# Finer interleaving of the stick-breaking attention steps with the layer-1 projection matmuls

A Trainium2 kernel in Tile, reviewed for correctness before it was run.

## The reference

~~~python
import jax, jax.numpy as jnp
from jax import lax
import numpy as np
D_MODEL = 1024
BATCH = 1
SEQ = 512
DEPTH = 2
CHUNK = 64
EPS = 1e-6
POOL_WINDOWS = (2, 4, 8, 16)
POOL_GROUP = D_MODEL // 4
POOL_WIDTH = 4 * POOL_GROUP
SGU_LEN = 128
SGU_HEAD_DIM = 128
SGU_WIDTH = D_MODEL
SGU_HEADS = SGU_WIDTH // SGU_HEAD_DIM
GLA_HEADS = 4
GLA_KW = D_MODEL // 2
GLA_VW = D_MODEL
GLA_DK = GLA_KW // GLA_HEADS
GLA_DV = GLA_VW // GLA_HEADS
GLA_RANK = 16
GLA_TAU = 16.0
SB_HEAD_DIM = 128
SB_WIDTH = D_MODEL
SB_HEADS = SB_WIDTH // SB_HEAD_DIM
SB_QBLOCK = 128
EVEN_SIZES = (POOL_WIDTH, SGU_WIDTH, SGU_WIDTH, POOL_WIDTH + SGU_WIDTH)
ODD_SIZES = (GLA_KW, GLA_KW, GLA_VW, GLA_RANK, SB_WIDTH, SB_WIDTH, SB_WIDTH, GLA_VW + SB_WIDTH)
EVEN_IN = sum(EVEN_SIZES)
ODD_IN = sum(ODD_SIZES)
EVEN_MIX = POOL_WIDTH + SGU_WIDTH
ODD_MIX = GLA_VW + SB_WIDTH
N_EVEN = (DEPTH + 1) // 2
N_ODD = DEPTH // 2
kernel_name = "hybrid_pool_sgu_gla_stickbreak_adaln"
def _split(t, sizes):
    idx = [int(i) for i in np.cumsum(sizes)[:-1]]
    return jnp.split(t, idx, axis=-1)
def rmsnorm(x, g):
    xf = x.astype(jnp.float32)
    y = xf * lax.rsqrt(jnp.mean(xf * xf, axis=-1, keepdims=True) + EPS)
    return (y * g.astype(jnp.float32)).astype(x.dtype)
def ada_modulate(x, c, norm_g, ada_w, ada_b):
    ada = jax.nn.silu(c) @ ada_w + ada_b
    shift, scale, gate = jnp.split(ada, 3, axis=-1)
    h = rmsnorm(x, norm_g) * (1.0 + scale[:, None, :]) + shift[:, None, :]
    return h, gate[:, None, :]
def pool_mixer(a, pool_w, pool_scale):
    B_, S, _ = a.shape
    af = a.astype(jnp.float32)
    cs = jnp.concatenate([jnp.zeros_like(af[:, :1]), jnp.cumsum(af, axis=1)], axis=1)
    t = np.arange(S)
    outs = []
    for g, w in enumerate(POOL_WINDOWS):
        sl = slice(g * POOL_GROUP, (g + 1) * POOL_GROUP)
        start = np.maximum(t + 1 - w, 0)
        count = jnp.asarray((t + 1 - start).astype(np.float32))
        win_sum = cs[:, 1:, sl] - cs[:, start, sl]
        outs.append(win_sum / count[None, :, None] - af[..., sl])
    p = jnp.stack(outs, axis=2).astype(a.dtype)
    y = jnp.einsum('bsgc,gcd->bsgd', p, pool_w).reshape(B_, S, POOL_WIDTH)
    return y * pool_scale
def spatial_gating(u, v, norm_g, w_s, b_s):
    B_, S, _ = u.shape
    n = S // SGU_LEN
    vh = rmsnorm(v, norm_g).reshape(B_, n, SGU_LEN, SGU_HEADS, SGU_HEAD_DIM)
    mask = jnp.tril(jnp.ones((SGU_LEN, SGU_LEN), dtype=bool))
    w = jnp.where(mask[None], w_s, jnp.zeros_like(w_s))
    z = jnp.einsum('hts,bnshd->bnthd', w, vh) + b_s.T[None, None, :, :, None]
    return u * z.reshape(B_, S, SGU_WIDTH)
def gla(q, k, v, log_a):
    B_, S = q.shape[:2]
    n = S // CHUNK
    r = lambda t: t.astype(jnp.float32).reshape(B_, n, CHUNK, *t.shape[2:])
    qf = r(q) * (GLA_DK ** -0.5)
    kf, vf, la = r(k), r(v), r(log_a)
    bcum = jnp.cumsum(la, axis=2)
    b_last = bcum[:, :, -1]
    q_dec = qf * jnp.exp(bcum)
    k_inv = kf * jnp.exp(-bcum)
    k_end = kf * jnp.exp(b_last[:, :, None] - bcum)
    mask = jnp.tril(jnp.ones((CHUNK, CHUNK), dtype=bool))
    att = jnp.einsum('bnthk,bnshk->bnhts', q_dec, k_inv)
    att = jnp.where(mask, att, 0.0)
    o_intra = jnp.einsum('bnhts,bnshv->bnthv', att, vf)
    def step(state, xs):
        qd, ke, vc, bl = xs
        o = jnp.einsum('bthk,bhkv->bthv', qd, state)
        state = jnp.exp(bl)[..., None] * state + jnp.einsum('bshk,bshv->bhkv', ke, vc)
        return state, o
    s0 = jnp.zeros((B_, GLA_HEADS, GLA_DK, GLA_DV), jnp.float32)
    xs = (jnp.moveaxis(q_dec, 1, 0), jnp.moveaxis(k_end, 1, 0), jnp.moveaxis(vf, 1, 0), jnp.moveaxis(b_last, 1, 0))
    _, o_inter = lax.scan(step, s0, xs)
    o = o_intra + jnp.moveaxis(o_inter, 0, 1)
    return o.reshape(B_, S, GLA_HEADS, GLA_DV).astype(v.dtype)
def stick_breaking(q, k, v):
    B_, S, H, Dh = q.shape
    scale = Dh ** -0.5
    outs = []
    for i in range(S // SB_QBLOCK):
        q0, q1 = i * SB_QBLOCK, (i + 1) * SB_QBLOCK
        z = jnp.einsum('bthd,bshd->bhts', q[:, q0:q1], k[:, :q1]).astype(jnp.float32) * scale
        strict = np.arange(q1)[None, :] < np.arange(q0, q1)[:, None]
        log_beta = jax.nn.log_sigmoid(z)
        log_1m = jnp.where(strict, jax.nn.log_sigmoid(-z), 0.0)
        after = lax.cumsum(log_1m, axis=3, reverse=True) - log_1m
        w = jnp.where(strict, jnp.exp(log_beta + after), 0.0)
        outs.append(jnp.einsum('bhts,bshd->bthd', w.astype(v.dtype), v[:, :q1]))
    return jnp.concatenate(outs, axis=1)
def even_layer(x, c, norm_g, ada_w, ada_b, in_w, pool_w, pool_scale, sgu_norm_g, sgu_w, sgu_b, out_w):
    h, gate_res = ada_modulate(x, c, norm_g, ada_w, ada_b)
    a, u, v, gate = _split(h @ in_w, EVEN_SIZES)
    ya = pool_mixer(a, pool_w, pool_scale)
    yb = spatial_gating(u, v, sgu_norm_g, sgu_w, sgu_b)
    y = jnp.concatenate([ya, yb], axis=-1) * jax.nn.silu(gate)
    return x + gate_res * (y @ out_w)
def odd_layer(x, c, norm_g, ada_w, ada_b, in_w, gate_w, gate_b, gla_norm_g, out_w):
    B_, S, _ = x.shape
    h, gate_res = ada_modulate(x, c, norm_g, ada_w, ada_b)
    gq, gk, gv, glr, sq, sk, sv, gate = _split(h @ in_w, ODD_SIZES)
    log_a = jax.nn.log_sigmoid((glr @ gate_w + gate_b).astype(jnp.float32)) / GLA_TAU
    hd = lambda t, n, d: t.reshape(B_, S, n, d)
    yc = gla(hd(gq, GLA_HEADS, GLA_DK), hd(gk, GLA_HEADS, GLA_DK), hd(gv, GLA_HEADS, GLA_DV),
             hd(log_a, GLA_HEADS, GLA_DK))
    yc = rmsnorm(yc, gla_norm_g).reshape(B_, S, GLA_VW)
    yd = stick_breaking(hd(sq, SB_HEADS, SB_HEAD_DIM), hd(sk, SB_HEADS, SB_HEAD_DIM),
                        hd(sv, SB_HEADS, SB_HEAD_DIM)).reshape(B_, S, SB_WIDTH)
    y = jnp.concatenate([yc, yd], axis=-1) * jax.nn.silu(gate)
    return x + gate_res * (y @ out_w)
def setup_inputs(seed: int = 0) -> dict:
    key = jax.random.key(seed)
    ks = jax.random.split(key, 20)
    nrm = lambda k, shape, s: jax.random.normal(k, shape, jnp.float32) * s
    return {
        "x": nrm(ks[0], (BATCH, SEQ, D_MODEL), 1.0),
        "c": nrm(ks[1], (BATCH, D_MODEL), 1.0),
        "ada_w": nrm(ks[2], (DEPTH, D_MODEL, 3 * D_MODEL), 0.5 * D_MODEL ** -0.5),
        "ada_b": nrm(ks[3], (DEPTH, 3 * D_MODEL), 0.02),
        "norm_g": 1.0 + nrm(ks[4], (DEPTH, D_MODEL), 0.05),
        "even_in_w": nrm(ks[5], (N_EVEN, D_MODEL, EVEN_IN), D_MODEL ** -0.5),
        "pool_w": nrm(ks[6], (N_EVEN, 4, POOL_GROUP, POOL_GROUP), POOL_GROUP ** -0.5),
        "pool_scale": 1.0 + nrm(ks[7], (N_EVEN, POOL_WIDTH), 0.1),
        "sgu_norm_g": 1.0 + nrm(ks[8], (N_EVEN, SGU_WIDTH), 0.05),
        "sgu_w": nrm(ks[9], (N_EVEN, SGU_HEADS, SGU_LEN, SGU_LEN), SGU_LEN ** -0.5),
        "sgu_b": 1.0 + nrm(ks[10], (N_EVEN, SGU_HEADS, SGU_LEN), 0.1),
        "even_out_w": nrm(ks[11], (N_EVEN, EVEN_MIX, D_MODEL), EVEN_MIX ** -0.5),
        "odd_in_w": nrm(ks[12], (N_ODD, D_MODEL, ODD_IN), D_MODEL ** -0.5),
        "gla_gate_w": nrm(ks[13], (N_ODD, GLA_RANK, GLA_KW), GLA_RANK ** -0.5),
        "gla_gate_b": nrm(ks[14], (N_ODD, GLA_KW), 0.1),
        "gla_norm_g": 1.0 + nrm(ks[15], (N_ODD, GLA_HEADS, GLA_DV), 0.05),
        "odd_out_w": nrm(ks[16], (N_ODD, ODD_MIX, D_MODEL), ODD_MIX ** -0.5),
        "final_g": 1.0 + nrm(ks[17], (D_MODEL,), 0.05),
    }
def reference(x, c, ada_w, ada_b, norm_g, even_in_w, pool_w, pool_scale, sgu_norm_g, sgu_w, sgu_b,
              even_out_w, odd_in_w, gla_gate_w, gla_gate_b, gla_norm_g, odd_out_w, final_g):
    for i in range(DEPTH):
        j = i // 2
        if i % 2 == 0:
            x = even_layer(x, c, norm_g[i], ada_w[i], ada_b[i], even_in_w[j], pool_w[j], pool_scale[j],
                           sgu_norm_g[j], sgu_w[j], sgu_b[j], even_out_w[j])
        else:
            x = odd_layer(x, c, norm_g[i], ada_w[i], ada_b[i], odd_in_w[j], gla_gate_w[j], gla_gate_b[j],
                          gla_norm_g[j], odd_out_w[j])
    return rmsnorm(x, final_g)
_drawn_inputs = setup_inputs
def setup_inputs(seed=0):
    import zlib
    import numpy as np
    out = dict(_drawn_inputs(seed))
    spreads = {}
    factors = {'pool_scale': 4.38,
     'sgu_norm_g': 8.0,
     'sgu_b': 3.662,
     'gla_gate_b': 8.0,
     'gla_norm_g': 8.0}
    for name, (base, spread) in spreads.items():
        noise = np.random.default_rng([zlib.crc32(name.encode()), seed]).standard_normal(out[name].shape)
        drawn = base * np.exp(spread * noise) if base else spread * noise
        out[name] = __import__('jax').numpy.asarray(drawn.astype(out[name].dtype))
    for name, factor in factors.items():
        out[name] = (out[name] * factor).astype(out[name].dtype)
    return out
~~~

## The kernel before

This version passed the check below.

~~~python
from contextlib import ExitStack
import numpy as np
import concourse.bass as bass
import concourse.tile as tile
from concourse import mybir
from concourse._compat import with_exitstack
F32 = mybir.dt.float32
F32R = mybir.dt.float32r
AF = mybir.ActivationFunctionType
ALU = mybir.AluOpType
PSUM = bass.MemoryType.PSUM
D = 1024
S = 512
P = 128
KT = D // P
TB = S // P
EPS = 1e-6
WINDOWS = (2, 4, 8, 16)
GLA_DK = 128
SB_DH = 128
C_NG = (0, 8)
C_AB = (16, 40)
C_PS = 64
C_SG = 72
C_GB = 80
C_GG = 84
N_COLS = 92
Y_ORDER = (tuple(range(8, 16)) + (6, 7, 4, 5, 2, 3, 0, 1), tuple(range(16)))
def pack_inputs(i):
    f = lambda a: np.ascontiguousarray(np.asarray(a))
    col = lambda a: np.asarray(a).reshape(-1, P).T
    def t_tiles(w, c0):
        k = w.shape[0] // (2 * P)
        return w[:, c0:c0 + 512].reshape(k, 2, P, 512).transpose(0, 2, 1, 3).reshape(k, P, 1024)
    def c_tiles(w, c0):
        k = w.shape[0] // (4 * P)
        return w[:, c0:c0 + 256].reshape(k, 4, P, 256).transpose(0, 2, 1, 3).reshape(k, P, 1024)
    ng, ab = np.asarray(i["norm_g"]), np.asarray(i["ada_b"])
    cols = np.concatenate(
        [col(ng[0]), col(ng[1]), col(ab[0]), col(ab[1]), col(i["pool_scale"]), col(i["sgu_norm_g"]),
         col(i["gla_gate_b"]), col(i["gla_norm_g"])], axis=1)
    w0 = np.asarray(i["even_in_w"])[0]
    w1 = np.asarray(i["odd_in_w"])[0]
    o0 = np.asarray(i["even_out_w"])[0].reshape(16, P, D)[list(Y_ORDER[0])].reshape(16 * P, D)
    o1 = np.asarray(i["odd_out_w"])[0].reshape(16, P, D)[list(Y_ORDER[1])].reshape(16 * P, D)
    g0 = 3072
    first = np.concatenate([w0[:, 2048:2560], w0[:, g0 + 1024:g0 + 1280]], axis=1).reshape(KT, P, 768)
    s0 = [t_tiles(w0, 2560)]
    for c in range(4):
        if c:
            s0.append(c_tiles(w0, g0 + 1024 + 256 * c))
        s0.append(c_tiles(w0, 1024 + 256 * c))
    for c in (3, 2, 1, 0):
        s0 += [c_tiles(w0, 256 * c), c_tiles(w0, g0 + 256 * c)]
    g1 = 5136
    s1 = [t_tiles(w1, 1024), t_tiles(w1, 1536)]
    for c in range(2):
        s1 += [c_tiles(w1, 512 + 256 * c), c_tiles(w1, 256 * c)]
    s1 += [t_tiles(w1, 4112), t_tiles(w1, 4624)]
    for c in range(4):
        s1 += [c_tiles(w1, 2064 + 256 * c), c_tiles(w1, 3088 + 256 * c), c_tiles(w1, g1 + 256 * c)]
    s1 += [c_tiles(w1, g1 + 256 * c) for c in range(4, 8)]
    return {
        "x": f(np.asarray(i["x"])[0]),
        "c": f(i["c"]),
        "cols": f(cols),
        "adaT": f(np.asarray(i["ada_w"]).transpose(0, 2, 1).reshape(48, P, D)),
        "wfirst": f(first),
        "w0": f(np.concatenate(s0)),
        "wo0": f(np.concatenate([t_tiles(o0, 0), t_tiles(o0, 512)])),
        "w1": f(np.concatenate(s1)),
        "wo1": f(np.concatenate([t_tiles(o1, 0), t_tiles(o1, 512)])),
        "wglr": f(w1[:, 2048:2064].reshape(KT, P, 16).transpose(1, 0, 2).reshape(P, KT * 16)),
        "poolw": f(np.asarray(i["pool_w"])[0].reshape(4, 2, P, 256).transpose(0, 2, 1, 3).reshape(4, P, 512)),
        "sguw": f(np.asarray(i["sgu_w"])[0].transpose(2, 0, 1).reshape(P, 1024)),
        "sgub": f(np.asarray(i["sgu_b"])[0].reshape(1, 1024)),
        "gatew": f(np.asarray(i["gla_gate_w"])[0]),
        "fg": f(np.asarray(i["final_g"]).reshape(1, D)),
    }
@with_exitstack
def trunk(ctx: ExitStack, tc: tile.TileContext, d, out):
    nc = tc.nc
    V, A, G, T = nc.vector, nc.scalar, nc.gpsimd, nc.tensor
    const = ctx.enter_context(tc.tile_pool(name="const", bufs=1))
    pool = ctx.enter_context(tc.tile_pool(name="work", bufs=1))
    psum = ctx.enter_context(tc.tile_pool(name="psum", bufs=1, space=PSUM))
    uid = [0]
    def nm(s):
        uid[0] += 1
        return f"{s}_{uid[0]}"
    def slot(tag, dt=F32):
        return pool.tile([P, 512], dt, name=nm(tag), tag=tag, bufs=BUFS[tag])
    def big(n):
        return pool.tile([P, D], F32, name=nm(n), tag="big", bufs=BUFS["big"])
    def sm(n="m", w=1):
        return pool.tile([P, w], F32, name=nm(n), tag="sm", bufs=16)
    def bank(tag="mm"):
        return psum.tile([P, 512], F32, name=nm(tag), tag=tag, bufs=MM_BUFS if tag == "mm" else 8 - MM_BUFS)
    ident = const.tile([P, P], F32, name="ident")
    G.memset(ident, 1.0)
    G.affine_select(out=ident, in_=ident, pattern=[[1, P]], compare_op=ALU.is_equal, fill=0.0, base=0,
                    channel_multiplier=-1)
    ones = const.tile([P, P], F32, name="ones")
    G.memset(ones, 1.0)
    ones_r = const.tile([P, P], F32R, name="ones_r")
    eps_c = const.tile([P, 1], F32, name="eps_c")
    G.memset(eps_c, EPS)
    one_c = const.tile([P, 1], F32, name="one_c")
    G.memset(one_c, 1.0)
    mhalf = const.tile([P, 1], F32, name="mhalf")
    G.memset(mhalf, -0.5)
    rcnt = const.tile([P, 16], F32, name="rcnt")
    for t in range(16):
        G.memset(rcnt[:, t:t + 1], float(np.float32(1.0) / np.float32(t + 1)))
    cols = const.tile([P, N_COLS], F32, name="cols")
    sc = big("sc")
    junk = const.tile([P, 512], mybir.dt.bfloat16, name="junk")
    c_row = big("c_row")
    nc.sync.dma_start(out=c_row[0:1], in_=d["c"])
    x = [const.tile([P, D], F32, name=f"x{t}") for t in range(TB)]
    for t in range(TB):
        nc.sync.dma_start(out=x[t], in_=d["x"][t * P:(t + 1) * P, :])
    nc.sync.dma_start(out=cols, in_=d["cols"])
    A.activation(out=c_row[0:1], in_=c_row[0:1], func=AF.Silu)
    for n in range(2):
        c = slice(n * 512, (n + 1) * 512)
        ps = bank("aux")
        T.matmul(ps, ones[0:1], c_row[0:1, c], start=True, stop=True)
        V.tensor_copy(out=sc[:, c], in_=ps)
    ada = const.tile([P, 48], F32, name="ada")
    gcol = const.tile([P, 16], F32, name="gcol")
    ss = const.tile([P, 32], F32, name="ss")
    const.tile([P, 24], F32, name="pad")
    h_hi = [const.tile([P, S], F32R, name=f"hhi{k}") for k in range(KT)]
    h_lo = [const.tile([P, S], F32R, name=f"hlo{k}") for k in range(KT)]
    def raw(src, w=1024):
        t = pool.tile([P, 1024], F32, name=nm("raw"), tag="raw", bufs=BUFS["raw"])
        nc.sync.dma_start(out=t[:, :w], in_=src)
        return t
    def ada_block(l, b):
        n = 24 * l + b
        t = raw(d["adaT"][n])
        V.tensor_tensor_reduce(out=t, in0=t, in1=sc, scale=1.0, scalar=cols[:, C_AB[l] + b:C_AB[l] + b + 1],
                               op0=ALU.mult, op1=ALU.add, accum_out=ada[:, n:n + 1])
        if 8 <= b < 16:
            k = b - 8
            V.scalar_tensor_tensor(out=gcol[:, 8 * l + k:8 * l + k + 1], in0=ada[:, n:n + 1], scalar=1.0,
                                   in1=cols[:, C_NG[l] + k:C_NG[l] + k + 1], op0=ALU.add, op1=ALU.mult)
    def split_w(t, w=1024):
        hi = pool.tile([P, 1024], F32R, name=nm("whi"), tag="whi", bufs=BUFS["w"])
        lo = pool.tile([P, 1024], F32R, name=nm("wlo"), tag="wlo", bufs=BUFS["w"])
        A.activation(out=hi[:, :w], in_=t[:, :w], func=AF.Copy)
        V.tensor_tensor(out=lo[:, :w], in0=t[:, :w], in1=hi.bitcast(F32)[:, :w], op=ALU.subtract)
        return hi, lo
    def split_into(hi, lo, src):
        A.activation(out=hi, in_=src, func=AF.Copy)
        V.tensor_tensor(out=lo, in0=src, in1=hi.bitcast(F32), op=ALU.subtract)
    def split_s(src, w=512, tag="r"):
        hi, lo = slot(tag, F32R), slot(tag, F32R)
        split_into(hi[:, :w], lo[:, :w], src)
        return hi, lo
    def mm3(o, lh, ll, rh, rl, start, stop):
        T.matmul(o, lh, rh, start=start, stop=False)
        T.matmul(o, lh, rl, start=False, stop=False)
        T.matmul(o, ll, rh, start=False, stop=stop)
    fill = []
    def fillers(n):
        for _ in range(min(n, len(fill))):
            fill.pop(0)()
    def stream(src, ahead=0):
        n, ready = [0], []
        def nxt():
            while len(ready) <= ahead and n[0] < src.shape[0]:
                ready.append(split_w(raw(src[n[0]])))
                n[0] += 1
            return ready.pop(0)
        def deepen(k):
            nonlocal ahead
            ahead = k
        nxt.deepen = deepen
        return nxt
    def c_unit(nxt, evac, between=lambda: None, mid=lambda: None):
        ps = [bank(), bank()]
        for kp in range(2):
            hi, lo = nxt()
            for j in range(2):
                for i in range(4):
                    k = 4 * kp + i
                    c = slice(i * 256 + j * P, i * 256 + (j + 1) * P)
                    mm3(ps[j], hi[:, c], lo[:, c], h_hi[k], h_lo[k], k == 0, k == KT - 1)
            if kp == 0:
                mid()
        between()
        for j in range(2):
            evac(j, ps[j])
    def t_unit(tiles, n, left, evac, tbs=range(TB), groups=None):
        ps = {t: bank() for t in tbs}
        held = {}
        for step in groups or [(tbs, range(n))]:
            if callable(step):
                step()
                continue
            ts, kps = step
            for kp in kps:
                if kp not in held:
                    held[kp] = tiles(kp), left(kp)
                (hi, lo), lefts = held[kp]
                for t in ts:
                    for i in range(2):
                        k = 2 * kp + i
                        lh, ll = lefts[i]
                        r = slice((t - tbs[0]) * P, (t - tbs[0] + 1) * P)
                        c = slice(i * 512, (i + 1) * 512)
                        mm3(ps[t], lh[:, r], ll[:, r], hi[:, c], lo[:, c], k == 0, k == 2 * n - 1)
        for t in tbs:
            evac(t, ps[t])
    def h_left(tbs=range(TB)):
        r = slice(tbs[0] * P, (tbs[-1] + 1) * P)
        return lambda kp: [(h_hi[2 * kp + i][:, r], h_lo[2 * kp + i][:, r]) for i in range(2)]
    def y_left(y, tbs, kept):
        r = slice(tbs[0] * P, (tbs[-1] + 1) * P)
        w = len(tbs) * P
        def f(kp):
            if kp in kept:
                return [(hi[:, r], lo[:, r]) for hi, lo in kept[kp]]
            if w == 512:
                tag = ("kq", "kq", "z", "r", "r", "r", "r", "r")[kp]
                halves = [split_s(y[2 * kp + i], tag=tag) for i in range(2)]
                if tag != "r":
                    kept[kp] = halves
                return halves
            hi, lo = slot("r", F32R), slot("r", F32R)
            c = [slice(i * w, (i + 1) * w) for i in range(2)]
            for i in range(2):
                split_into(hi[:, c[i]], lo[:, c[i]], y[2 * kp + i][:, r])
            return [(hi[:, c[i]], lo[:, c[i]]) for i in range(2)]
        return f
    def rms_scale(ssq, n, w=1):
        r = sm("rstd", w)
        G.tensor_scalar(out=r, in0=ssq, scalar1=1.0 / n, scalar2=EPS, op0=ALU.mult, op1=ALU.add)
        G.tensor_tensor(out=r, in0=r, in1=mhalf.to_broadcast([P, w]), op=ALU.pow)
        return r
    def normalise(t, rstd, n=None):
        n = n if n is not None else big("n")
        V.tensor_scalar(out=n, in0=x[t], scalar1=rstd, scalar2=None, op0=ALU.mult)
        return n
    def modulate(l, k, tbs, xn):
        w = P * len(tbs)
        r = slice(tbs[0] * P, tbs[0] * P + w)
        ps = bank("aux")
        for i, t in enumerate(tbs):
            T.transpose(ps[:, i * P:(i + 1) * P], xn[t][:, k * P:(k + 1) * P], ident)
        h = slot("silu")
        g, b = gcol[:, 8 * l + k:8 * l + k + 1], ada[:, 24 * l + k:24 * l + k + 1]
        if l == 0 and k == 0:
            V.tensor_scalar(out=h, in0=ps, scalar1=g, scalar2=b, op0=ALU.mult, op1=ALU.add)
        else:
            A.activation(out=h[:, :w], in_=ps[:, :w], func=AF.Identity, scale=g, bias=b)
        if l or k:
            A.activation(out=h_hi[k][:, r], in_=h[:, :w], func=AF.Copy)
        else:
            V.tensor_copy(out=h_hi[k][:, r], in_=h[:, :w])
        V.tensor_tensor(out=h_lo[k][:, r], in0=h[:, :w], in1=h_hi[k].bitcast(F32)[:, r], op=ALU.subtract)
    def gate_rows(l):
        g = big("gbc")
        for n in range(2):
            ps = bank("aux")
            for i in range(4):
                c = 24 * l + 16 + 4 * n + i
                t = pool.tile([P, P], F32, name=nm("rep"), tag="diag", bufs=4)
                V.tensor_scalar(out=t, in0=ones, scalar1=ada[:, c:c + 1], scalar2=None, op0=ALU.mult)
                T.transpose(ps[:, i * P:(i + 1) * P], t, ident)
            A.copy(out=g[:, n * 512:(n + 1) * 512], in_=ps)
        return g
    def square(src, c):
        A.activation(out=junk, in_=src, func=AF.Square, accum_out=ss[:, c:c + 1])
    def out_proj(wo, y, gbc, ssc, after, mid=lambda: None):
        kept = {}
        def evac(n):
            def f(t, ps):
                c = slice(n * 512, (n + 1) * 512)
                u = slot("misc")
                V.tensor_tensor(out=u, in0=ps, in1=gbc[:, c], op=ALU.mult)
                V.tensor_tensor(out=x[t][:, c], in0=x[t][:, c], in1=u, op=ALU.add)
                square(x[t][:, c], ssc + 2 * t + n)
            return f
        t_unit(lambda kp: split_w(raw(wo[kp])), 8, y_left(y, range(TB), kept), evac(0))
        mid()
        late = lambda: None
        for tbs in ((0, 1), (2, 3)):
            t_unit(lambda kp: split_w(raw(wo[8 + kp])), 8, y_left(y, tbs, kept), evac(1), tbs,
                   ((tbs, (0, 1, 2)), late, (tbs, (3, 4)), (tbs[:1], (5, 6, 7)), (tbs[1:], (5, 6, 7))))
            late = after(tbs)
        return late
    def token_rstd(t, ssc):
        s = sm("ssum")
        V.tensor_tensor(out=s, in0=ss[:, ssc + 2 * t:ssc + 2 * t + 1], in1=ss[:, ssc + 2 * t + 1:ssc + 2 * t + 2],
                        op=ALU.add)
        return rms_scale(s, D)
    xn = []
    for t in range(TB):
        n = big("n")
        A.activation(out=n, in_=x[t], func=AF.Square, accum_out=ss[:, t:t + 1])
        r = rms_scale(ss[:, t:t + 1], D)
        if t < TB - 1:
            normalise(t, r, n)
        else:
            A.mul(out=n, in_=x[t], mul=r)
        xn.append(n)
    def silu_to(dst):
        def f(j, ps):
            dst[j] = slot("silu")
            A.activation(out=dst[j], in_=ps, func=AF.Silu)
        return f
    v_ps = [bank() for _ in range(TB)]
    g_ps = [bank() for _ in range(2)]
    w_first = {}
    def prepare(k):
        ada_block(0, 8 + k)
        ada_block(0, k)
        w_first[k] = split_w(raw(d["wfirst"][k], 768), 768)
        modulate(0, k, range(TB), xn)
    prepare(0)
    for k in range(KT):
        if k + 1 < KT:
            prepare(k + 1)
        hi, lo = w_first.pop(k)
        for t in range(TB):
            r = slice(t * P, (t + 1) * P)
            mm3(v_ps[t], h_hi[k][:, r], h_lo[k][:, r], hi[:, :512], lo[:, :512], k == 0, k == KT - 1)
        for j in range(2):
            c = slice(512 + j * P, 512 + (j + 1) * P)
            mm3(g_ps[j], hi[:, c], lo[:, c], h_hi[k], h_lo[k], k == 0, k == KT - 1)
    V.tensor_copy(out=ones_r, in_=ones)
    v = [big("v") for _ in range(TB)]
    def tok_evac(dst, n):
        c = slice(n * 512, (n + 1) * 512)
        def f(t, ps):
            if t % 2:
                V.tensor_copy(out=dst[t][:, c], in_=ps)
            else:
                A.copy(out=dst[t][:, c], in_=ps)
        return f
    def tok_square(dst, n, ssc):
        for t in range(TB):
            square(dst[t][:, n * 512:(n + 1) * 512], ssc + 2 * t + n)
    for t in range(TB):
        tok_evac(v, 0)(t, v_ps[t])
    sg = [None, None]
    for j in range(2):
        silu_to(sg)(j, g_ps[j])
    tok_square(v, 0, 8)
    for b in range(16, 24):
        fill.append(lambda b=b: ada_block(0, b))
    for k in range(KT):
        fill.append(lambda k=k: ada_block(1, 8 + k))
        fill.append(lambda k=k: ada_block(1, k))
    for b in range(16, 24):
        fill.append(lambda b=b: ada_block(1, b))
    sguw, sgub = [slot("kq"), slot("kq")], [slot("kq"), slot("kq")]
    for n in range(2):
        c = slice(n * 512, (n + 1) * 512)
        nc.sync.dma_start(out=sguw[n], in_=d["sguw"][:, c])
        nc.sync.dma_start(out=sgub[n], in_=d["sgub"][:, c].to_broadcast([P, 512]))
        G.affine_select(out=sguw[n], in_=sguw[n], pattern=[[0, 4], [1, P]], compare_op=ALU.is_ge, fill=0.0,
                        base=0, channel_multiplier=-1)
    nxt = stream(d["w0"])
    t_unit(lambda kp: nxt(), 4, h_left(), tok_evac(v, 1))
    tok_square(v, 1, 8)
    for t in range(TB):
        r = token_rstd(t, 8)
        V.tensor_scalar(out=v[t], in0=v[t], scalar1=r, scalar2=None, op0=ALU.mult)
    y = [None] * 16
    for g in range(4):
        if g:
            sg = [None, None]
            c_unit(nxt, silu_to(sg))
            fillers(2)
        zs = [None, None]
        def gating():
            for j in range(2):
                hd = 2 * g + j
                c = slice((hd % 4) * P, (hd % 4 + 1) * P)
                ps = bank("aux")
                for t in range(TB):
                    T.matmul(ps[:, t * P:(t + 1) * P], v[t][:, hd * P:(hd + 1) * P], sguw[hd // 4][:, c], start=True,
                             stop=True)
                zs[j] = slot("z")
                V.scalar_tensor_tensor(
                    out=zs[j].rearrange("p (t q) -> p t q", t=TB), in0=ps.rearrange("p (t q) -> p t q", t=TB),
                    scalar=cols[:, C_SG + hd:C_SG + hd + 1],
                    in1=sgub[hd // 4][:, c].unsqueeze(1).to_broadcast([P, TB, P]), op0=ALU.mult, op1=ALU.add)
                G.tensor_tensor(out=zs[j], in0=zs[j], in1=sg[j], op=ALU.mult)
        def u_evac(j, ps):
            t = slot("y")
            V.tensor_tensor(out=t, in0=ps, in1=zs[j], op=ALU.mult)
            y[8 + 2 * g + j] = t
        if g:
            gating()
        c_unit(nxt, u_evac, gating if g == 0 else lambda: None)
        fillers(2)
    def pool_prep(g, ps):
        w = WINDOWS[g]
        a = slot("sp")
        A.copy(out=a, in_=ps)
        s, n = a, 1
        while n < w:
            q = slot("z")
            V.tensor_tensor(out=q[:, n:], in0=s[:, n:], in1=s[:, :S - n], op=ALU.add)
            V.tensor_copy(out=q[:, :n], in_=s[:, :n])
            s, n = q, 2 * n
        p = slot("misc")
        V.scalar_tensor_tensor(out=p, in0=s, scalar=1.0 / w, in1=a, op0=ALU.mult, op1=ALU.subtract)
        e = sm("edge", 16)
        V.tensor_tensor(out=e[:, :w - 1], in0=s[:, :w - 1], in1=rcnt[:, :w - 1], op=ALU.mult)
        V.tensor_tensor(out=p[:, :w - 1], in0=e[:, :w - 1], in1=a[:, :w - 1], op=ALU.subtract)
        return split_s(p)
    def pool_out(g, pwh, pwl, p, sg):
        for j in range(2):
            ps = bank("aux")
            for i in range(2):
                c = slice(i * 256 + j * P, i * 256 + (j + 1) * P)
                mm3(ps, pwh[:, c], pwl[:, c], p[i][0], p[i][1], i == 0, i == 1)
            t = slot("y")
            V.scalar_tensor_tensor(out=t, in0=ps, scalar=cols[:, C_PS + 2 * g + j:C_PS + 2 * g + j + 1],
                                   in1=sg[j], op0=ALU.mult, op1=ALU.mult)
            y[2 * g + j] = t
    prev = None
    for g in (3, 2, 1, 0):
        sg, p = [None, None], [None, None]
        def prep(j, ps):
            p[j] = pool_prep(g, ps)
        pw = slot("kq")
        nc.sync.dma_start(out=pw, in_=d["poolw"][g])
        pwh, pwl = split_s(pw)
        c_unit(nxt, prep)
        fillers(2)
        if prev:
            pool_out(*prev)
        c_unit(nxt, silu_to(sg))
        fillers(2)
        prev = g, pwh, pwl, p, sg
    pool_out(*prev)
    fillers(len(fill))
    gbc = gate_rows(0)
    def ln1(tbs):
        xn = {t: normalise(t, token_rstd(t, 16)) for t in tbs}
        def late():
            for k in range(KT):
                modulate(1, k, tbs, xn)
        return late
    pre = []
    def preload():
        pre.append(tc.keep_in_program_order(A.preload_act_table_set("natural_log_exp_and_others")))
    late = out_proj(d["wo0"], [y[i] for i in Y_ORDER[0]], gbc, 16, ln1, preload)
    nxt = stream(d["w1"])
    gv = [big("gv") for _ in range(TB)]
    t_unit(lambda kp: nxt(), 4, h_left(), tok_evac(gv, 0),
           groups=(late, ((0, 1), (0, 1, 2)), ((2, 3), (0, 1, 2)), ((0, 1, 2, 3), (3,))))
    glr_w = pool.tile([P, 1024], F32R, name="glr_w", tag="whi", bufs=BUFS["w"])
    G.memset(glr_w.bitcast(F32), 0.0)
    gl_raw = pool.tile([P, 128], F32, name="gl_raw", tag="diag", bufs=4)
    nc.sync.dma_start(out=gl_raw, in_=d["wglr"])
    gwv = glr_w.rearrange("p (k c) -> p k c", k=KT)
    grv = gl_raw.rearrange("p (k c) -> p k c", k=KT)
    A.activation(out=gwv[:, :, 0:16], in_=grv, func=AF.Copy)
    V.tensor_tensor(out=gwv[:, :, 16:32], in0=grv, in1=gwv[:, :, 0:16].bitcast(F32), op=ALU.subtract)
    gate_w = slot("silu")
    nc.sync.dma_start(out=gate_w[0:16], in_=d["gatew"])
    nc.sync.dma_start(out=gate_w[16:32], in_=d["gatew"])
    ps = bank("aux")
    for k in range(KT):
        T.matmul(ps, gwv[:, k, :], h_hi[k], start=k == 0, stop=False)
        T.matmul(ps, gwv[:, k, :], h_lo[k], start=False, stop=k == KT - 1)
    glr = slot("silu")
    A.copy(out=glr[0:32], in_=ps[0:32])
    def decay(hd):
        ps = bank("aux")
        T.matmul(ps, gate_w[0:32, hd * P:(hd + 1) * P], glr[0:32], start=True, stop=True)
        bias = cols[:, C_GB + hd:C_GB + hd + 1]
        t = slot("misc")
        A.activation(out=t, in_=ps, func=AF.Abs, bias=bias)
        m = slot("misc")
        V.tensor_scalar(out=m, in0=ps, scalar1=bias, scalar2=0.0, op0=ALU.add, op1=ALU.min)
        A.activation(out=t, in_=t, func=AF.Exp, scale=-1.0)
        A.activation(out=t, in_=t, func=AF.Ln, bias=one_c)
        V.tensor_tensor(out=m, in0=m, in1=t, op=ALU.subtract)
        b = slot("misc")
        for n in range(8):
            c = slice(n * 64, (n + 1) * 64)
            V.tensor_tensor_scan(out=b[:, c], data0=ones[:, :64], data1=m[:, c], initial=0.0, op0=ALU.mult,
                                 op1=ALU.add)
        e, ei, kf = slot("z"), slot("z"), slot("sp")
        A.activation(out=e, in_=b, func=AF.Exp, scale=1.0 / 16)
        A.activation(out=ei, in_=b, func=AF.Exp, scale=-1.0 / 16)
        bv = b.rearrange("p (n c) -> p n c", c=64)
        V.tensor_tensor(out=kf.rearrange("p (n c) -> p n c", c=64), in0=bv[:, :, 63:64].to_broadcast([P, 8, 64]),
                        in1=bv, op=ALU.subtract)
        A.activation(out=kf, in_=kf, func=AF.Exp, scale=1.0 / 16)
        return e, ei, kf
    t_unit(lambda kp: nxt(), 4, h_left(), tok_evac(gv, 1))
    atts = [pool.tile([P, 2 * P], F32, name=f"att{i}") for i in range(2)]
    for t in atts:
        G.memset(t, 0.0)
    half = lambda t: t.rearrange("p (n b c) -> p n b c", b=2, c=64)
    y = [None] * 16
    for c in range(2):
        dec = [decay(2 * c + j) for j in range(2)]
        k1, k2, k3, qd, qi = ([None, None] for _ in range(5))
        def k_evac(j, ps):
            e, ei, kf = (half(t) for t in dec[j])
            k1[j], k2[j], k3[j] = slot("kq"), slot("kq"), slot("kq")
            a, b, z, q = half(k1[j]), half(k2[j]), half(k3[j]), half(ps)
            V.tensor_tensor(out=a[:, :, 0], in0=q[:, :, 0], in1=ei[:, :, 0], op=ALU.mult)
            V.tensor_tensor(out=z[:, :, 1], in0=q[:, :, 1], in1=kf[:, :, 1], op=ALU.mult)
            V.tensor_tensor(out=b[:, :, 0], in0=q[:, :, 0], in1=kf[:, :, 0], op=ALU.mult)
            V.tensor_tensor(out=b[:, :, 1], in0=q[:, :, 1], in1=ei[:, :, 1], op=ALU.mult)
            V.tensor_tensor(out=z[:, :, 0], in0=b[:, :, 0], in1=e[:, :, 1, 63:64].to_broadcast([P, 4, 64]),
                            op=ALU.mult)
        c_unit(nxt, k_evac)
        edec = [None, None]
        def q_evac(j, ps):
            e = half(dec[j][0])
            qd[j], qi[j] = slot("r"), slot("r")
            V.scalar_tensor_tensor(out=qd[j], in0=ps, scalar=GLA_DK ** -0.5, in1=dec[j][0], op0=ALU.mult,
                                   op1=ALU.mult)
            a, b = half(qd[j]), half(qi[j])
            G.tensor_copy(out=b[:, :, 0], in_=a[:, :, 0])
            V.tensor_tensor(out=b[:, :, 1], in0=a[:, :, 1], in1=e[:, :, 0, 63:64].to_broadcast([P, 4, 64]),
                            op=ALU.mult)
            edec[j] = sm("edec", 4)
            V.tensor_tensor(out=edec[j], in0=e[:, :, 0, 63], in1=e[:, :, 1, 63], op=ALU.mult)
        c_unit(nxt, q_evac)
        o = [slot("y") for _ in range(4)]
        st = [None, None]
        for p in range(TB):
            r = slice(p * P, (p + 1) * P)
            ps = bank("aux")
            for j in range(2):
                ra, rb = slice(p * P, p * P + 64), slice(p * P + 64, (p + 1) * P)
                T.matmul(ps[0:64, j * P:j * P + 64], k1[j][:, ra], qd[j][:, ra], start=True, stop=True)
                T.matmul(ps[:, j * P + 64:(j + 1) * P], k2[j][:, r], qd[j][:, rb], start=True, stop=True)
            att = atts[p % 2]
            av = att.rearrange("p (j q) -> p j q", j=2)
            pv = ps[:, :2 * P].rearrange("p (j q) -> p j q", j=2)
            A.copy(out=av[0:64, :, 0:64], in_=pv[0:64, :, 0:64])
            V.tensor_copy(out=av[:, :, 64:128], in_=pv[:, :, 64:128])
            G.affine_select(out=att, in_=att, pattern=[[0, 2], [1, P]], compare_op=ALU.is_ge, fill=0.0, base=0,
                            channel_multiplier=-1)
            ps = bank("aux")
            for j in range(2):
                for vt in range(2):
                    c0 = j * 256 + vt * P
                    ov = ps[:, (2 * j + vt) * P:(2 * j + vt + 1) * P]
                    T.matmul(ov, gv[p][:, 512 * c + c0:512 * c + c0 + P], att[:, j * P:(j + 1) * P], start=True, stop=p == 0)
                    if p:
                        T.matmul(ov, st[j][:, vt * P:(vt + 1) * P], qi[j][:, r], start=False, stop=True)
            for i in range(4):
                A.copy(out=o[i][:, r], in_=ps[:, i * P:(i + 1) * P])
            if p == TB - 1:
                break
            ps = bank("aux")
            for j in range(2):
                T.transpose(ps[:, j * P:(j + 1) * P], k3[j][:, r], ident)
            kt = pool.tile([P, 2 * P], F32, name=nm("kt"), tag="kt", bufs=1)
            V.tensor_copy(out=kt, in_=ps[:, :2 * P])
            ps = bank("aux")
            for j in range(2):
                c0 = j * 256
                T.matmul(ps[:, c0:c0 + 256], kt[:, j * P:(j + 1) * P], gv[p][:, 512 * c + c0:512 * c + c0 + 256], start=True, stop=True)
            for j in range(2):
                new = pool.tile([P, 256], F32, name=nm("st"), tag="st", bufs=4)
                if p:
                    V.scalar_tensor_tensor(out=new, in0=st[j], scalar=edec[j][:, p:p + 1],
                                           in1=ps[:, j * 256:(j + 1) * 256], op0=ALU.mult, op1=ALU.add)
                else:
                    V.tensor_copy(out=new, in_=ps[:, j * 256:(j + 1) * 256])
                st[j] = new
        for j in range(2):
            hd = 2 * c + j
            q0, q1 = slot("misc"), slot("misc")
            A.activation(out=q0, in_=o[2 * j], func=AF.Square)
            A.activation(out=q1, in_=o[2 * j + 1], func=AF.Square)
            V.tensor_tensor(out=q0, in0=q0, in1=q1, op=ALU.add)
            ps = bank("aux")
            qh, ql = split_s(q0)
            T.matmul(ps, ones_r, qh, start=True, stop=False)
            T.matmul(ps, ones_r, ql, start=False, stop=True)
            A.activation(out=q1, in_=ps, func=AF.Ln, scale=1.0 / 256, bias=eps_c)
            A.activation(out=q1, in_=q1, func=AF.Exp, scale=-0.5)
            for vt in range(2):
                i = 2 * hd + vt
                t = o[2 * j + vt]
                V.scalar_tensor_tensor(out=t, in0=t, scalar=cols[:, C_GG + i:C_GG + i + 1], in1=q1, op0=ALU.mult,
                                       op1=ALU.mult)
                y[i] = t
    sv = [big("sv") for _ in range(TB)]
    for n in range(2):
        t_unit(lambda kp: nxt(), 4, h_left(), tok_evac(sv, n))
    PIECES = (((0, 3),), ((0, 2), (384, 0)), ((0, 1),))
    WID = (512, 512, 256)
    DIAG = (384, 256, 128)
    def strictly_causal(t, i):
        c = t[:, DIAG[i]:WID[i]]
        G.affine_select(out=c, in_=c, pattern=[[0, (WID[i] - DIAG[i]) // P], [-1, P]], compare_op=ALU.is_ge, fill=0.0,
                        base=-1, channel_multiplier=1)
    def stick_weights(hd, q, k):
        block = {}
        for i, w in enumerate(WID):
            ps = bank("aux")
            for c0, t in PIECES[i]:
                T.matmul(ps[:, c0:c0 + (t + 1) * P], q[:, t * P:(t + 1) * P], k[:, :(t + 1) * P], start=True, stop=True)
            z, sp = slot("z"), slot("sp")
            V.tensor_copy(out=z[:, :w], in_=ps[:, :w])
            A.activation(out=sp[:, :w], in_=ps[:, :w], func=AF.Abs)
            A.activation(out=sp[:, :w], in_=sp[:, :w], func=AF.Exp, scale=-1.0)
            A.activation(out=sp[:, :w], in_=sp[:, :w], func=AF.Ln, bias=one_c)
            V.scalar_tensor_tensor(out=sp[:, :w], in0=z[:, :w], scalar=0.0, in1=sp[:, :w], op0=ALU.max, op1=ALU.add)
            strictly_causal(sp, i)
            for c0, t in PIECES[i]:
                n = (t + 1) * P
                r = sp[:, c0:c0 + n][:, ::-1]
                V.tensor_tensor_scan(out=r, data0=ones[:, 0:1].to_broadcast([P, n]), data1=r, initial=0.0,
                                     op0=ALU.mult, op1=ALU.add)
                for s in range(t + 1):
                    block[t, s] = z[:, c0 + s * P:c0 + (s + 1) * P]
            V.tensor_tensor(out=z[:, :w], in0=z[:, :w], in1=sp[:, :w], op=ALU.subtract)
            A.activation(out=z[:, :w], in_=z[:, :w], func=AF.Exp)
            strictly_causal(z, i)
        return block
    def stick_turn(hd, block):
        wt = {}
        for rows in ((0,), (1, 3), (2,)):
            ps, u, c0 = bank("aux"), slot("r"), 0
            for s in rows:
                for t in range(s, TB):
                    c = c0 + (t - s) * P
                    T.transpose(ps[:, c:c + P], block[t, s], ident)
                wt[s] = u[:, c0:c0 + (TB - s) * P]
                c0 += (TB - s) * P
            A.copy(out=u[:, :c0], in_=ps[:, :c0])
        return wt
    def stick_out(hd, wt):
        ps = bank("aux")
        for s in (0, 1, 2, 3):
            T.matmul(ps[:, s * P:], sv[s][:, hd * P:(hd + 1) * P], wt[s], start=s == 0, stop=s == 3)
        y[8 + hd] = slot("y")
        return A.copy(out=y[8 + hd], in_=ps)
    def gate_exp(t, ps):
        u = slot("silu")
        A.activation(out=u, in_=ps, func=AF.Abs)
        A.activation(out=u, in_=u, func=AF.Exp, scale=-1.0)
        A.activation(out=u, in_=u, func=AF.Ln, bias=one_c)
        V.scalar_tensor_tensor(out=u, in0=ps, scalar=0.0, in1=u, op0=ALU.min, op1=ALU.subtract)
        V.tensor_tensor(out=t, in0=t, in1=ps, op=ALU.mult)
        A.activation(out=u, in_=u, func=AF.Exp)
        V.tensor_tensor(out=t, in0=t, in1=u, op=ALU.mult)
    q, k, block, wt = {}, {}, {}, {}
    last = []
    def step_z(hd):
        block[hd] = stick_weights(hd, q.pop(hd), k.pop(hd))
    def step_turn(hd):
        wt[hd] = stick_turn(hd, block.pop(hd))
    def step_out(hd):
        last.append(stick_out(hd, wt.pop(hd)))
    steps = {}
    for c in range(4):
        for hd, z in ((2 * c, 6 * c + 4), (2 * c + 1, 6 * c + 6)):
            for dt, f in ((0, step_z), (3, step_turn), (4, step_out)):
                steps.setdefault(z + dt, []).append((f, hd))
    half = [0]
    def boundary():
        for f, hd in sorted(steps.pop(half[0], []), key=lambda e: e[1]):
            f(hd)
        half[0] += 1
    def sb_proj(dst, c, scale):
        def f(j, ps):
            dst[2 * c + j] = slot("kq")
            A.mul(out=dst[2 * c + j], in_=ps, mul=scale)
        return f
    def gated(c):
        return lambda j, ps: gate_exp(y[2 * c + j], ps)
    nxt.deepen(1)
    with tc.manual_schedule(engines={T.engine}):
        for c in range(4):
            for f in (sb_proj(q, c, SB_DH ** -0.5), sb_proj(k, c, 1.0), gated(c)):
                c_unit(nxt, f, mid=boundary)
                boundary()
        held = []
        for c in range(4, 8):
            sg = [None, None]
            def multiply(c=c, sg=sg):
                for j in range(2):
                    t = y[2 * c + j]
                    G.tensor_tensor(out=t, in0=t, in1=sg[j], op=ALU.mult)
            def evac(j, ps, sg=sg):
                held.append((sg, j, ps))
            c_unit(nxt, evac, mid=boundary)
            held.append(multiply)
            boundary()
            if not steps:
                for e in held:
                    if callable(e):
                        e()
                        continue
                    with tc.issue_after(last[-1].ins):
                        silu_to(e[0])(e[1], e[2])
                held.clear()
    gbc = gate_rows(1)
    fg = big("fg")
    nc.sync.dma_start(out=fg, in_=d["fg"].to_broadcast([P, D]))
    def final(tbs):
        for t in tbs:
            r = token_rstd(t, 24)
            V.tensor_tensor(out=x[t][:, 512:], in0=x[t][:, 512:], in1=fg[:, 512:], op=ALU.mult)
            A.mul(out=x[t][:, :512], in_=x[t][:, :512], mul=r)
            V.tensor_scalar(out=x[t][:, 512:], in0=x[t][:, 512:], scalar1=r, scalar2=None, op0=ALU.mult)
            for n, e in ((1, nc.sync), (0, nc.scalar)):
                c = slice(n * 512, (n + 1) * 512)
                e.dma_start(out=out[t * P:(t + 1) * P, c], in_=x[t][:, c])
        return lambda: None
    def scale_first():
        for t in range(TB):
            V.tensor_tensor(out=x[t][:, :512], in0=x[t][:, :512], in1=fg[:, :512], op=ALU.mult)
    out_proj(d["wo1"], [y[i] for i in Y_ORDER[1]], gbc, 24, final, scale_first)
BUFS = {"big": 5, "y": 16, "kq": 8, "z": 6, "sp": 3, "r": 7, "misc": 3, "silu": 2, "raw": 4, "w": 3}
MM_BUFS = 6
def kernel(**inputs):
    import concourse.bacc as _bacc
    from concourse.bass_utils import run_bass_kernel_spmd as _run
    nc = _bacc.Bacc("TRN2", target_bir_lowering=False, num_devices=1, dynamic_dma_scratch_size=2048)
    arrays = {f"in_{n}": a for n, a in pack_inputs(inputs).items()}
    aps = {n[3:]: nc.dram_tensor(n, a.shape, mybir.dt.from_np(a.dtype), kind="ExternalInput").ap()
           for n, a in arrays.items()}
    out = nc.dram_tensor("out", (S, D), F32, kind="ExternalOutput").ap()
    with tile.TileContext(nc) as tc:
        trunk(tc, aps, out)
    r = _run(nc, [arrays], core_ids=[0])
    return np.asarray(r.results[0]["out"]).reshape(1, S, D)
~~~

## The change

The stick-breaking heads were inserted into the TensorE stream in whole steps at half-unit boundaries of the q, k and gate projections. This version cuts the weights and the transposes of each head into three pieces and offers a slot after every quarter of a `c_unit`, so the small pieces are spread between blocks of projection matmuls. ScalarE and VectorE then get more even work, and TensorE waits less on the `aux` banks. The arithmetic of each head is kept; only the place where each piece is issued moves.

~~~diff
--- before.py
+++ after.py
@@ -178,19 +178,19 @@
             nonlocal ahead
             ahead = k
         nxt.deepen = deepen
         return nxt
-    def c_unit(nxt, evac, between=lambda: None, mid=lambda: None):
+    def c_unit(nxt, evac, between=lambda: None, quarter=lambda: None):
         ps = [bank(), bank()]
         for kp in range(2):
             hi, lo = nxt()
             for j in range(2):
                 for i in range(4):
                     k = 4 * kp + i
                     c = slice(i * 256 + j * P, i * 256 + (j + 1) * P)
                     mm3(ps[j], hi[:, c], lo[:, c], h_hi[k], h_lo[k], k == 0, k == KT - 1)
-            if kp == 0:
-                mid()
+                if kp == 0 or j == 0:
+                    quarter()
         between()
         for j in range(2):
             evac(j, ps[j])
     def t_unit(tiles, n, left, evac, tbs=range(TB), groups=None):
@@ -603,44 +603,40 @@
     def strictly_causal(t, i):
         c = t[:, DIAG[i]:WID[i]]
         G.affine_select(out=c, in_=c, pattern=[[0, (WID[i] - DIAG[i]) // P], [-1, P]], compare_op=ALU.is_ge, fill=0.0,
                         base=-1, channel_multiplier=1)
-    def stick_weights(hd, q, k):
-        block = {}
-        for i, w in enumerate(WID):
-            ps = bank("aux")
-            for c0, t in PIECES[i]:
-                T.matmul(ps[:, c0:c0 + (t + 1) * P], q[:, t * P:(t + 1) * P], k[:, :(t + 1) * P], start=True, stop=True)
-            z, sp = slot("z"), slot("sp")
-            V.tensor_copy(out=z[:, :w], in_=ps[:, :w])
-            A.activation(out=sp[:, :w], in_=ps[:, :w], func=AF.Abs)
-            A.activation(out=sp[:, :w], in_=sp[:, :w], func=AF.Exp, scale=-1.0)
-            A.activation(out=sp[:, :w], in_=sp[:, :w], func=AF.Ln, bias=one_c)
-            V.scalar_tensor_tensor(out=sp[:, :w], in0=z[:, :w], scalar=0.0, in1=sp[:, :w], op0=ALU.max, op1=ALU.add)
-            strictly_causal(sp, i)
-            for c0, t in PIECES[i]:
-                n = (t + 1) * P
-                r = sp[:, c0:c0 + n][:, ::-1]
-                V.tensor_tensor_scan(out=r, data0=ones[:, 0:1].to_broadcast([P, n]), data1=r, initial=0.0,
-                                     op0=ALU.mult, op1=ALU.add)
-                for s in range(t + 1):
-                    block[t, s] = z[:, c0 + s * P:c0 + (s + 1) * P]
-            V.tensor_tensor(out=z[:, :w], in0=z[:, :w], in1=sp[:, :w], op=ALU.subtract)
-            A.activation(out=z[:, :w], in_=z[:, :w], func=AF.Exp)
-            strictly_causal(z, i)
-        return block
-    def stick_turn(hd, block):
-        wt = {}
-        for rows in ((0,), (1, 3), (2,)):
-            ps, u, c0 = bank("aux"), slot("r"), 0
-            for s in rows:
-                for t in range(s, TB):
-                    c = c0 + (t - s) * P
-                    T.transpose(ps[:, c:c + P], block[t, s], ident)
-                wt[s] = u[:, c0:c0 + (TB - s) * P]
-                c0 += (TB - s) * P
-            A.copy(out=u[:, :c0], in_=ps[:, :c0])
-        return wt
+    def stick_weights(q, k, i, block):
+        w = WID[i]
+        ps = bank("aux")
+        for c0, t in PIECES[i]:
+            T.matmul(ps[:, c0:c0 + (t + 1) * P], q[:, t * P:(t + 1) * P], k[:, :(t + 1) * P], start=True, stop=True)
+        z, sp = slot("z"), slot("sp")
+        V.tensor_copy(out=z[:, :w], in_=ps[:, :w])
+        A.activation(out=sp[:, :w], in_=ps[:, :w], func=AF.Abs)
+        A.activation(out=sp[:, :w], in_=sp[:, :w], func=AF.Exp, scale=-1.0)
+        A.activation(out=sp[:, :w], in_=sp[:, :w], func=AF.Ln, bias=one_c)
+        V.scalar_tensor_tensor(out=sp[:, :w], in0=z[:, :w], scalar=0.0, in1=sp[:, :w], op0=ALU.max, op1=ALU.add)
+        strictly_causal(sp, i)
+        for c0, t in PIECES[i]:
+            n = (t + 1) * P
+            r = sp[:, c0:c0 + n][:, ::-1]
+            V.tensor_tensor_scan(out=r, data0=ones[:, 0:1].to_broadcast([P, n]), data1=r, initial=0.0,
+                                 op0=ALU.mult, op1=ALU.add)
+            for s in range(t + 1):
+                block[t, s] = z[:, c0 + s * P:c0 + (s + 1) * P]
+        V.tensor_tensor(out=z[:, :w], in0=z[:, :w], in1=sp[:, :w], op=ALU.subtract)
+        A.activation(out=z[:, :w], in_=z[:, :w], func=AF.Exp)
+        strictly_causal(z, i)
+    TURNS = ((0,), (1, 3), (2,))
+    def stick_turn(block, rows, wt):
+        ps, u, c0 = bank("aux"), slot("r"), 0
+        for s in rows:
+            for t in range(s, TB):
+                c = c0 + (t - s) * P
+                T.transpose(ps[:, c:c + P], block[t, s], ident)
+            wt[s] = u[:, c0:c0 + (TB - s) * P]
+            c0 += (TB - s) * P
+        A.copy(out=u[:, :c0], in_=ps[:, :c0])
     def stick_out(hd, wt):
         ps = bank("aux")
         for s in (0, 1, 2, 3):
             T.matmul(ps[:, s * P:], sv[s][:, hd * P:(hd + 1) * P], wt[s], start=s == 0, stop=s == 3)
@@ -654,26 +650,24 @@
         V.scalar_tensor_tensor(out=u, in0=ps, scalar=0.0, in1=u, op0=ALU.min, op1=ALU.subtract)
         V.tensor_tensor(out=t, in0=t, in1=ps, op=ALU.mult)
         A.activation(out=u, in_=u, func=AF.Exp)
         V.tensor_tensor(out=t, in0=t, in1=u, op=ALU.mult)
-    q, k, block, wt = {}, {}, {}, {}
-    last = []
-    def step_z(hd):
-        block[hd] = stick_weights(hd, q.pop(hd), k.pop(hd))
-    def step_turn(hd):
-        wt[hd] = stick_turn(hd, block.pop(hd))
-    def step_out(hd):
-        last.append(stick_out(hd, wt.pop(hd)))
+    q, k, last = {}, {}, []
     steps = {}
+    def add_head(hd, at):
+        block, wt = {}, {}
+        for i in range(3):
+            steps.setdefault(at + i, []).append(lambda i=i: stick_weights(q[hd], k[hd], i, block))
+            steps.setdefault(at + 9 + i, []).append(lambda i=i: stick_turn(block, TURNS[i], wt))
+        steps.setdefault(at + 12, []).insert(0, lambda: last.append(stick_out(hd, wt)))
     for c in range(4):
-        for hd, z in ((2 * c, 6 * c + 4), (2 * c + 1, 6 * c + 6)):
-            for dt, f in ((0, step_z), (3, step_turn), (4, step_out)):
-                steps.setdefault(z + dt, []).append((f, hd))
-    half = [0]
+        add_head(2 * c, 12 * c + 8)
+        add_head(2 * c + 1, 12 * c + 14)
+    count = [0]
     def boundary():
-        for f, hd in sorted(steps.pop(half[0], []), key=lambda e: e[1]):
-            f(hd)
-        half[0] += 1
+        for f in steps.pop(count[0], []):
+            f()
+        count[0] += 1
     def sb_proj(dst, c, scale):
         def f(j, ps):
             dst[2 * c + j] = slot("kq")
             A.mul(out=dst[2 * c + j], in_=ps, mul=scale)
@@ -683,9 +677,9 @@
     nxt.deepen(1)
     with tc.manual_schedule(engines={T.engine}):
         for c in range(4):
             for f in (sb_proj(q, c, SB_DH ** -0.5), sb_proj(k, c, 1.0), gated(c)):
-                c_unit(nxt, f, mid=boundary)
+                c_unit(nxt, f, quarter=boundary)
                 boundary()
         held = []
         for c in range(4, 8):
             sg = [None, None]
@@ -694,9 +688,9 @@
                     t = y[2 * c + j]
                     G.tensor_tensor(out=t, in0=t, in1=sg[j], op=ALU.mult)
             def evac(j, ps, sg=sg):
                 held.append((sg, j, ps))
-            c_unit(nxt, evac, mid=boundary)
+            c_unit(nxt, evac, quarter=boundary)
             held.append(multiply)
             boundary()
             if not steps:
                 for e in held:
~~~

## The check

The check is the build for the chip, then a run in the instruction-level simulator with its race detector on. The run must end, and the outputs must be finite and agree with the reference within bounds. The ways it can end:

A. it passes
B. a data race: two accesses to the same memory (SBUF, PSUM or DRAM) that nothing orders, a PSUM bank conflict among them
C. a semaphore race: a wait that different increments can meet, or an increment or clear that is not ordered with a wait and can change what the wait sees
D. deadlock or hang: instructions wait on each other for ever, whether the build finds the cycle, the simulator stops, or the run times out
E. NaN or inf turns up in an output or on the way
F. wrong values: finite, but they differ from the reference by more than the check allows
G. a read of memory that was never written or still holds another tile's data, or an access out of bounds
H. the build refuses the kernel: no space, an operand or instruction that the hardware rules do not allow, or a check of the builder such as low-precision accumulation
I. the chip stops the program with an error

## The review, before the run

**Boundary arithmetic.** `c_unit` calls `quarter` three times (kp0/j0, kp0/j1, kp1/j0), and the caller adds one `boundary()`. Unit u therefore owns counts 4u to 4u+3. There are 16 units, so counts run from 0 to 63.

**Inputs of the heads.** Pair c's k is evacuated at the end of unit 3c+1, before count 12c+7. `add_head(2 * c, 12 * c + 8)` starts after that. Safe.

**Closures.** `block`, `wt` and `hd` belong to one `add_head` call, and `i=i` binds the piece. `q` and `k` are not rebound before use. At count `at + 12`, `stick_out` stands ahead of the first weights of head `hd + 2`, which a later `add_head` call appends behind it. Safe.

**Slots `z` (6).** Head 2c writes three at 12c+8..10, and its transposes finish by 12c+19. Head 2c+1 holds the other three. Head 2c+2 starts at 12c+20. Safe.

**Slots `r` (7) and `sp` (3).** A head's three `r` tiles live from +9 to +12, and the next head's turns start at +15. Each `sp` tile lives within one piece. Safe.

**Slots `kq` (8).** Pair c is last read at 12c+16. Pair c+2 first writes at the end of unit 3c+6, just before count 12c+27. Safe.

**`aux` (2 banks).** Each piece takes one bank, and its evacuation needs no later TensorE work. Safe.

**Numerics.** Matmul operands, start/stop flags, scans and masks are the same as before. All three weight pieces precede the first turn, and all turns precede the output.

**`mm` banks in the last four units: the place that deserves the least trust.** `MM_BUFS = 6`, and each `c_unit` takes two banks. In units 12 to 15, `evac` does not read PSUM; it only does `held.append((sg, j, ps))`. The reads are issued under `if not steps:`, so the banks stay held until every head step has been popped.

- Before: head 7 started at half 24, and its output came at half 28, the middle of unit 14. `steps` was empty at the end of unit 14, so units 12, 13 and 14 held exactly six banks and were then drained. Unit 15 reused them.
- After: head 7 is `add_head(7, 50)`. Its weights are at 50..52, turns at 59, 60, 61 and output at 62. Unit 14 ends at count 59, and `steps` still holds 60, 61 and 62. The drain is skipped there, and `steps` becomes empty only inside unit 15 (60..63).

Unit 15 therefore asks for `mm` tiles seven and eight while six are held.

Reordering by Tile could save this only if the SiLU of unit 12 could run early. Two lines prevent that.

- `with tc.issue_after(last[-1].ins):` puts every SiLU that drains a bank behind head 7's `stick_out` copy on ScalarE.
- `tc.manual_schedule(engines={T.engine})` appears to keep TensorE in code order. Head 7's remaining transposes and its output matmuls (60..62) then come after unit 15's first matmul.

The cycle is as follows. Unit 15's first matmul waits for an `mm` bank. The bank waits for unit 12's SiLU. The SiLU waits for head 7's output copy. The copy waits for TensorE work queued behind unit 15's first matmul. Nothing breaks this cycle, so the slot allocation should fail when the kernel is built.

The stretch from +8 quarters (four halves) to +12, plus the start one quarter later, moved the last output past the end of unit 14. The drain condition and the bank count were not adjusted. A pass is possible only if the manual schedule lets TensorE take the head's work ahead of the blocked matmul.

**Races, NaN, unwritten reads.** Tile supplies the synchronisation, and every `z`, `sp` and `wt` range read has been written.

Chances: A 6%, B 1%, C 1%, D 87%, E 1%, F 1%, G 1%, H 2%, I 0%.

Forecast: D.

## The result

The version deadlocked.

~~~text
DeadlockException: Deadlock detected!
Tile rep_1118_5870 (needed by I-5871, InstTensorScalarPtr from kernel.py::271) is waiting for a slot of tag 'diag' of pool 'work' (bufs=4); all of that tag's slots are held by rep_1113_5856, rep_1114_5859, rep_1115_5862, rep_1116_5865.
Tile z_1147_5976 (needed by I-5978, InstTensorTensor from kernel.py::157) is waiting for a slot of tag 'z' of pool 'work' (bufs=6); all of that tag's slots are held by z_1058_5543, z_1061_5570, z_1069_5605, z_1144_5971, z_1145_5972, z_1146_5975.
Tile mm_1092_5754 (needed by I-5762, InstMatmult from kernel.py::163) is waiting for a slot of tag 'mm' of pool 'psum' (bufs=6); all of that tag's slots are held by mm_1043_5472, mm_1044_5473, mm_1063_5583, mm_1064_5584, mm_1080_5678, mm_1081_5679.
Tile whi_1135_5929 (needed by I-5931, InstActivation from kernel.py::152) is waiting for a slot of tag 'whi' of pool 'work' (bufs=3); all of that tag's slots are held by whi_1088_5719, whi_1095_5758, whi_1128_5891.
Tile raw_1162_6079 (needed by I-6080, InstDMACopy from kernel.py::138) is waiting for a slot of tag 'raw' of pool 'work' (bufs=4); all of that tag's slots are held by raw_1134_5927, raw_1141_5965, raw_1148_6003, raw_1155_6041.
If the tiles on a line above must be live at the same time, raise bufs= for their tag or give some of them another tag.
  line 730, in kernel: with tile.TileContext(nc) as tc:
~~~

## The repair

A later version passed the same check. Against the failing version:

~~~diff
--- before.py
+++ after.py
@@ -689,8 +689,9 @@
                     G.tensor_tensor(out=t, in0=t, in1=sg[j], op=ALU.mult)
             def evac(j, ps, sg=sg):
                 held.append((sg, j, ps))
-            c_unit(nxt, evac, quarter=boundary)
-            held.append(multiply)
+            c_unit(nxt, evac if c >= 6 else gated(c), quarter=boundary)
+            if c >= 6:
+                held.append(multiply)
             boundary()
             if not steps:
                 for e in held:
~~~

## Why

**Fault.** Units 12 to 15 are the `c_unit` calls of `for c in range(4, 8)`. Their `evac` reads nothing and only does `held.append((sg, j, ps))`. Each unit takes two `mm` banks, `MM_BUFS = 6`, and the drain runs only under `if not steps:`. Three units therefore fit, provided the heads are finished by the end of unit 14.

**Counts.** Each unit now calls `boundary()` four times, so unit u owns counts 4u to 4u+3. `add_head(2 * c + 1, 12 * c + 14)` starts head 7 at 50. Its weights are at 50 to 52, its turns at 59 to 61 and its output at 62. Unit 14 ends at 59 with 60 to 62 still in `steps`, so the drain is skipped and unit 15 asks for a seventh bank.

In the version before, head 7 started at half 24 and its output came at half 28, in the middle of unit 14. The drain ran at the end of that unit.

**Tile names.** The first number in a name comes from `nm`, which counts allocations in code order. Starting from `mm_1043` and counting on:

- Unit 12 takes 1043 and 1044, and `z_1058` and `z_1061` fall on counts 50 and 51.
- Unit 13 takes 1063 and 1064, and `z_1069` falls on count 52.
- Unit 14 takes 1080 and 1081. Two weight loads, head 6's output and the first turn of head 7 carry the count to 1091.
- Unit 15 begins at 1092, and its weight load gives `whi_1095`.

The message names exactly these six holders and this waiter.

**Order of the cycle.**

- In code order the holders come first (units 12 to 14), then the waiter (unit 15's first matmul), then head 7's counts 60 to 62. The SiLUs that free the holders come last.
- The waiter needs a bank, and a bank needs a SiLU.
- The SiLUs stand under `with tc.issue_after(last[-1].ins):`, where `last[-1]` is head 7's `stick_out` copy.
- That copy needs TensorE transposes and matmuls that stand after the waiter, inside `tc.manual_schedule(engines={T.engine})`.

**Other lines of the message.** They are downstream of the stalled TensorE.

- `rep_1118` is the fifth `diag` tile of `gate_rows(1)`, behind four that await transposes.
- `z_1147` belongs to `y_left`, and three of the `z` holders are head 7's weights.
- `whi_1088` and `whi_1095` are unit 15's own weights, and the `raw` tiles queue behind them.

Raising the `bufs` of those tags would leave the cycle in place. Raising `mm` to eight would leave `8 - MM_BUFS`, that is zero, banks for `aux`.

**Repair.** `c_unit(nxt, evac if c >= 6 else gated(c), quarter=boundary)` removes the fault. Units 12 and 13 are drained at once by `gate_exp`, which carries no edge to head 7. It multiplies into `y[8]` to `y[11]`, the outputs of heads 0 to 3, issued at counts 20, 26, 32 and 38. Only units 14 and 15 now hold banks, four of six. This is a cure, since the demand itself falls.

`if c >= 6: held.append(multiply)` does not break the cycle. It goes with the first line: `gate_exp` already multiplies, and `sg` stays `[None, None]` for those units.

**Not settled.** No run shows whether dropping only `issue_after`, or only the manual schedule, would also let the build through. Starting head 7 early enough to end by count 59 would let the drain run at the end of unit 14 by the same arithmetic, but its `z` and `aux` slots would have to be recounted against heads 5 and 6, and it was not run.

## On a chip

The build stops with a `DeadlockException`, so no program reaches a chip. The cycle is in the required order itself and not in a strict checker: the Trainium skill's "Debugging Trainium Hangs" gives an unsatisfiable set of dependencies or waits as a cause of kernel hangs, so a program issued in that order would be expected to hang (not run).

## The review in hindsight

The review was right in letter and mechanism. The deciding step was turning the new offsets into counts and testing them against the unchanged drain condition: "Unit 14 ends at count 59, and `steps` still holds 60, 61 and 62." It then followed the release of a bank through `issue_after(last[-1].ins)` back to TensorE work behind unit 15's first matmul. The message's `mm` line shows that waiter and those six holders. Its comparison with the older schedule (half 28, middle of unit 14) also explains why the earlier version passed. It left open how strictly the manual schedule orders TensorE. The deadlock agrees with its reading.

## What to carry to other kernels

When a change moves steps later in a schedule, find every condition that waits for the schedule to empty, such as `if not steps:`, and recompute the trip at which it becomes true. Then count the buffers held until that trip against the tag's `bufs`. If the releasing instruction is tied by an explicit edge to work issued after the waiter on an engine kept in order, the scheduler may have no way out. In a long deadlock message, look for a tag all of whose holders are freed only by work after the waiter in code order; the other tags may merely be queued behind it.
